# A change to a kernel

A Trainium2 kernel in Tile for eight cores. Each change is traced through the code before it is run; then its result is given, and at the end why.

## The inputs

From the reference program:

~~~python
D_MODEL = 1024
BATCH = 1
SEQ = 256
DEPTH = 2
N_META = 16
MIX_WIDTH = 512
N_BRANCH = 3
N_Q_HEADS = 8
N_KV_HEADS = 2
HEAD_DIM = 64
Q_GROUP = N_Q_HEADS // N_KV_HEADS
WINDOW = 128
BLOCK = 128
ROPE_THETA = 10000.0
SSM_GROUP_SIZE = 16
SSM_GROUPS = MIX_WIDTH // SSM_GROUP_SIZE
SSM_STATE = 64
DT_MIN = 1e-3
DT_MAX = 1e-1
POOL_WINDOWS = (2, 4, 8, 16)
POOL_GROUP = MIX_WIDTH // len(POOL_WINDOWS)
D_FF = 4 * D_MODEL
EPS = 1e-6
NEG_INF = -1e30
Q_W = N_Q_HEADS * HEAD_DIM
KV_W = N_KV_HEADS * HEAD_DIM
OFF_Q = 0
OFF_K = OFF_Q + Q_W
OFF_V = OFF_K + KV_W
OFF_SSM = OFF_V + KV_W
OFF_POOL = OFF_SSM + MIX_WIDTH
OFF_GATE = OFF_POOL + MIX_WIDTH
D_IN = OFF_GATE + N_BRANCH * D_MODEL
kernel_name = "hybrid_gated_swa_s5_pool_encoder"
~~~

The reference program's inputs, by name, type and shape, before any split over the cores:

~~~text
x: bfloat16 [1, 256, 1024]
meta_tokens: bfloat16 [16, 1024]
norm_mix: bfloat16 [2, 1024]
w_in: bfloat16 [2, 1024, 4864]
attn_sink: bfloat16 [2, 8]
ssm_lam_re: bfloat16 [2, 2, 32, 64]
ssm_lam_im: bfloat16 [2, 2, 32, 64]
ssm_log_dt: bfloat16 [2, 2, 32]
ssm_b_re: bfloat16 [2, 2, 32, 64, 16]
ssm_b_im: bfloat16 [2, 2, 32, 64, 16]
ssm_c_re: bfloat16 [2, 2, 32, 16, 64]
ssm_c_im: bfloat16 [2, 2, 32, 16, 64]
ssm_d: bfloat16 [2, 512]
ssm_glu_w: bfloat16 [2, 512, 512]
ssm_glu_b: bfloat16 [2, 512]
pool_w: bfloat16 [2, 4, 128, 128]
pool_scale: bfloat16 [2, 512]
w_branch: bfloat16 [2, 3, 512, 1024]
w_out: bfloat16 [2, 1024, 1024]
norm_mlp: bfloat16 [2, 1024]
w_up: bfloat16 [2, 1024, 4096]
w_down: bfloat16 [2, 4096, 1024]
norm_final: bfloat16 [1024]
~~~

## The kernel

This version passes the check below. Parts that the changes do not touch are left out, as marked.

~~~python
import numpy as np
import ml_dtypes
import concourse.bass as bass
from concourse import mybir
BF = mybir.dt.bfloat16
F32 = mybir.dt.float32
ALU = mybir.AluOpType
ACT = mybir.ActivationFunctionType
AX = mybir.AxisListType
D = 1024
L = 272
NTOK = 256
# ... lines 13 to 15 left out
CH = 34
T = 8
EPS = 1e-6
MAGIC = 12582912.0
def input_shard_spec():
    A = ("core_a", "core_b", "hbm")
    return {
# ... lines 23 to 37 left out
        "w_out": (None, None, A),
        "w_up": (None, None, A),
        "w_down": (None, None, A),
# ... lines 41 to 48 stand in the diff
    bwd = list(range(8, -1, -1)) + [0] + [1, 8]
    c0 = np.zeros((128, 64 + NP), np.float32)
# ... lines 51 to 54 left out
    ang = np.arange(L)[None, :] * inv[:, None]
    cos, sin = np.cos(ang), np.sin(ang)
    c64 = np.concatenate([cos, cos])
# ... lines 58 to 64 stand in the diff
        q = q0 + np.arange(128)
        ok = (np.abs(q[:, None] - k[None, :]) <= 128) | (k[None, :] < NM)
        mask[:, i, 1:] = np.where(ok, 0.0, -1e30)
    pb = np.zeros((8, 128, 3, L), np.float32)
    t = np.arange(L)
    s = np.arange(384)
    for r in range(8):
# ... lines 72 to 74 left out
        B = ((s[:, None] >= lo[None]) & (s[:, None] < hi[None])) / (hi - lo)[None].astype(np.float64)
        B = B - (s[:, None] == t[None])
        pb[r] = B.reshape(3, 128, L).transpose(1, 0, 2)
    return c0, rope.astype(bf), mask.astype(bf), pb.astype(bf)
def kernel(tc, ins, outs):
# ... lines 80 to 92 left out
    ):
        hg = [sb.tile([128, 8, L], BF, name="hg")] * 2
        sg = [sb.tile([8, 384], BF, name=f"sg{l}") for l in range(2)]
        yg = [[sb.tile([128, 4, L], BF, name=f"yg{c}") for c in range(3)]] * 2
# ... lines 97 to 103 left out
        A_ = nc.scalar
        c0 = sb.tile([128, 64 + NP], F32, name="c0")
        ident = c0[:, 0:64].bitcast(BF)
        idb = ident
        kvc = c0[:, 64:64 + 8 * NK].rearrange("p (a k) -> p a k", k=NK)
        stepc = c0[:, 64 + 8 * NK:]
        rope = sb.tile([128, 2, L], BF, name="rope")
        mask = sb.tile([128, 5, 273], BF, name="mask")
        pb = sb.tile([128, 3, L], BF, name="pb")
        xt = sb.tile([128, 2, 128], BF, name="xt")
# ... lines 114 to 116 left out
        ones = sb.tile([128, 128], BF, name="ones")
        Zs = sb.tile([64, 4, 240], BF, name="Zs")
# ... lines 119 to 141 stand in the diff
        for ci, nm in enumerate(("ssm_c_re", "ssm_c_im")):
            nc.gpsimd.dma_start(out=cnat[:, :, ci, :], in_=ins[nm].rearrange("l d g p n -> (d g p) l n"))
# ... lines 144 to 154 stand in the diff
        def load(dst, src):
            nc.sync.dma_start(out=dst, in_=src)
        def load_proj(l):
            w = W[l]
            wi = ins["w_in"][l].rearrange("(p j) n -> p j n", j=8)
            kv = (pid // 4) * 64
            load(w["U"][:], wi[:, :, bass.ds(pid * 64 + OFF_SSM, 64)])
            load(w["A"][:, :, 0:64], wi[:, :, bass.ds(pid * 64, 64)])
            load(w["A"][:, :, 64:128], wi[:, :, bass.ds(kv + OFF_K, 64)])
            if l == 0:
                load(rope[:], rope_d[:, :, :])
            load(w["VP"][:, :, 0:64], wi[:, :, bass.ds(kv + OFF_V, 64)])
            load(w["VP"][:, :, 64:128], wi[:, :, bass.ds(pid * 64 + OFF_POOL, 64)])
            if l == 0:
                load(dcol[:], ins["ssm_d"].rearrange("l (g p) -> p (l g)", p=16))
                load(skb[:], ins["attn_sink"].rearrange("l o -> o l").partition_broadcast(128).rearrange("p o l -> p (o l)"))
                load(mask[:, 0:3], mask_d[:, 0:3, :])
# ... lines 172 to 186 stand in the diff
            load(w["out"][:], ins["w_out"][l].rearrange("(p j) n -> p j n", j=8))
            if l == 0:
# ... lines 189 to 193 left out
        def load_dn(l, hf):
            gate(W[l]["dn"][0:1, 4 * hf, 0, 0:1])
# ... lines 196 to 201 stand in the diff
            v.memset(sg[l][:, L:], 1.0)
        X = sb.tile([128, 2, 4, CH + 1], BF, name="X")
# ... lines 204 to 206 left out
        def mm(out, lhsT, rhs, start, stop, skip=False):
            nc.tensor.matmul(out, lhsT, rhs, start=start, stop=stop, skip_group_check=skip)
        def warm(src, n):
            wp = pacc.tile([128, 512], F32, name="wp", tag="acc")
            for _ in range(n):
# ... lines 212 to 288 stand in the diff
            e.memset(d0[:, :, :, 0:1], 0.0)
            SSM[l]["d0"] = d0
# ... lines 291 to 311 stand in the diff
            def k1(t_):
                return t_[:, :, 10:11].rearrange("p a b -> p (a b)")
            nre = sb.tile([128, 8], F32, name="nre")
            fre = sb.tile([128, 8], F32, name="fre")
            fim = sb.tile([128, 8], F32, name="fim")
# ... lines 317 to 326 stand in the diff
            v.tensor_tensor(fim[:], fim[:], den[:], ALU.mult)
            bbb = [sb.tile([128, 8, 16], BF, name=f"bbb{c}") for c in range(2)]
# ... lines 329 to 336 left out
            v.tensor_tensor(bbb[1][:], tb[2][:], tb[3][:], ALU.add)
            R["bbb"] = bbb
# ... lines 339 to 350 stand in the diff
            id5 = ident.rearrange("k (d q g p) -> k g d q p", d=2, q=2, g=2)
            for g2 in range(2):
                for c in range(2):
                    mm(ctp[g2 * 64:(g2 + 1) * 64, c].rearrange("n (d q) p -> n d q p", d=2),
                       cnat[:, l, c, :], id5[:, g2], True, True)
            ct = sb.tile([128, 2, 4, 16], BF, name="ct", tag="ct")
            ctn = sb.tile([128, 4, 16], BF, name="ctn", tag="ctn")
            A_.copy(ct[:], ctp[:])
            A_.mul(ctn[:], ctp[:, 1], -1.0)
            SSM[l]["ct"] = (ct[:, 0], ct[:, 1], ctn[:])
# ... lines 361 to 366 left out
        def emit_G(l, c, e, nm):
            S = SSM[l]
            if "G" not in S:
                S["G"] = [sb.tile([128, 4, 10, 16], BF, name=f"G{i}", tag=f"G{i}") for i in range(2)]
            E, (c0_, c1_, cn) = S["E"], S["ct"]
            sh = [128, 4, 10, 16]
            if c == 0:
                combine(e, S["G"][0], E[0][:], E[1][:], c0_, c1_, ALU.subtract, 10, sh, nm)
            else:
                combine(e, S["G"][1], E[0][:], E[1][:], cn, c0_, ALU.subtract, 10, sh, nm)
        def emit_H(l):
            S = SSM[l]
            H = [sb.tile([128, 4, 8, 16], BF, name=f"H{i}", tag=f"H{i}") for i in range(2)]
            S["H"] = H
            sh = [128, 4, 8, 16]
# ... lines 382 to 385 left out
        def emit_m1(l):
            S = SSM[l]
            m1p = pt.tile([128, 4, 2, 128], BF, name="m1p", tag="pt")
            for c in range(2):
# ... lines 390 to 396 stand in the diff
                            dcol[:, l * 4:l * 4 + 4].unsqueeze(2).to_broadcast([16, 4, 16]), ALU.mult)
            SSM[l]["dd"] = dd
        def emit_taps(l):
            S = SSM[l]
            bbb, Gt, dd, c0_ = R["bbb"], S["G"], S["dd"], l * 4
            tap = sb.tile([16, 4, 240], BF, name="tap", tag="tap")
            tps = [ps.tile([16, 2, 240], F32, name=f"tp{gg}", tag="tb" if gg else "mm", **({"bufs": 1} if gg else {}))
                   for gg in range(2)]
            for q in range(2):
                for d in range(2):
                    for c in range(2):
                        for gg in range(2):
                            rows = slice(gg * 64, gg * 64 + 64)
                            cols = slice(112, 240) if d == 0 else slice(0, 128)
                            mm(tps[gg][:, q, cols], bbb[c][rows, c0_ + 2 * d + q, :],
                               Gt[c][rows, 2 * d + q, 1:9, :].rearrange("p a b -> p (a b)"),
                               start=(d == 0 and c == 0 and q == 0), stop=False, skip=True)
            for gg in range(2):
# ... lines 415 to 448 stand in the diff
        with tc.collective(replica_groups=G8, shared_outs=shared, sems=25) as cc:
            si = [0]
            def gather(dst, src, pat):
                sem = cc.sems[si[0]]
                si[0] += 1
                inc = cc.remote_dma_broadcast_einops(dst, src, remote_sem=sem, repeat=pat,
                                                      sizes={"j": dst.shape[1]} if " j " in pat else None)
                cc.wait_inc(sem, inc, acquire=[dst])
            def send_h(hf, gain, dst, nm, n):
                hb = sb.tile([128, L], BF, name="hb" + nm, tag="hb")
# ... lines 459 to 470 left out
            alloc_weights(1)
            load_proj(0)
# ... lines 473 to 521 stand in the diff
                    mm(rp[:, 0:CH], ow[:, 112 - 16 * s:240 - 16 * s], sg[l][:, s:L:8], s == 0, s == 7)
                mm(rp[:, CH:CH + L], ones[0:8, :], sg[l][:, 0:L], True, True)
                for i in range(3):
                    mm(rp[:, CH + L + i:CH + L + i + 1], sg[l][:, i * 128:(i + 1) * 128], ones[0:8, 0:1], True, True)
                rl = sb.tile([128, NR], F32, name="rl", tag="rl")
# ... lines 527 to 564 stand in the diff
                        q = sgm % 2
                        for g2 in range(2):
                            rhs = U[:, q * 2 + g2, :]
# ... lines 568 to 576 stand in the diff
                v.tensor_tensor(T1[:], Sp[:], S["cos"], ALU.mult)
# ... lines 578 to 585 stand in the diff
                v.tensor_tensor_scan(fl(Z), fl(S["d0"]), fl(Wt), 0.0, ALU.mult, ALU.add)
                T3 = sb.tile(sh, BF, name="T3", tag="T1")
                T4 = sb.tile(sh, BF, name="T4", tag="T2")
# ... lines 589 to 596 stand in the diff
                        mm(Yp[g2][:, q], S["KT"][:, 2 * q + g2], U[:, 2 * q + g2, :], q == 0, False, skip=True)
                for q in range(2):
                    for d in range(2):
                        for c in range(2):
                            for g2 in range(2):
# ... lines 602 to 605 left out
                                mm(Yp[g2][:, q], S["G"][c][rows, sgm, k0:k0 + 8, :].rearrange("p a b -> p (a b)"), rhs,
                                   False, q == 1 and d == 1 and c == 1, skip=True)
                zc = sb.tile([128, 4, CH], BF, name="zc", tag="zc")
# ... lines 609 to 622 stand in the diff
                        mm(zp[:, t::8], Fs[:, t, 48 - 16 * g:112 - 16 * g], zc[:, g, :],
                           t == 0 and g == 0, t == 7 and g == 3, skip=True)
                zT = sb.tile([64, L], BF, name="zT", tag="zT")
# ... lines 626 to 655 stand in the diff
                    gp = ps.tile([128, L], F32, name="g_ps", tag="mm")
                    for j in range(8):
                        mm(gp[:, 0:n], w["Gt"][:, c, j, :], HG[:, j, t0:L], j == 0, j == 7)
                    gs = sb.tile([128, L], F32, name=f"gs{c}", tag=f"gm{c}")
                    v.tensor_tensor(gs[:, 0:n], gp[:, 0:n], rbc[:, t0:L], ALU.mult)
# ... lines 661 to 684 stand in the diff
                    mm(op[:, 0:n], vp[0:nk, kk, 0:64], pts[0:nk, kk, 0:n], kk == 0, kk == 2)
# ... lines 686 to 693 stand in the diff
                    gp = ps.tile([128, L], F32, name="gl_ps", tag="mm")
# ... lines 695 to 700 left out
                def branch(c, rhs, wt):
                    bp = ps.tile([128, L], F32, name="br_ps", tag="mm")
                    for j in range(4):
                        mm(bp[:, 0:n], wt[:, j, :], rhs[:, j, 0:n], j == 0, j == 3)
# ... lines 705 to 710 stand in the diff
                m0 = branch(0, yg[l][0], w["br"][:, 0])
# ... lines 712 to 725 left out
                hb = send_h(hm[:, 0:n], gcol[:, 2 + l:3 + l], hmg[l][:, :, 0:n], f"m{l}", n)
# ... lines 727 to 740 left out
                def up_chunk(jj):
# ... lines 742 to 746 left out
                    aa = sb.tile([128, L], BF, name=f"aa{jj}", tag=f"aa{jj}")
# ... lines 748 to 750 left out
                if l == 0:
                    emit_rang(1)
# ... lines 753 to 759 stand in the diff
                    r2 = sb.tile([128, L], F32, name="r2", tag="sinr")
                    A_.activation(r2l[:], r2p[:], ACT.Ln, scale=1.0 / D)
                    A_.activation(r2[:], r2l[:], ACT.Exp, scale=-1.0)
# ... lines 763 to 779 stand in the diff
                    v.tensor_tensor(h[:], dm[:], hm[:], ALU.add)
                    hb = send_h(h[:], gcol[:, 1:2], hg[1][:], "1", L)
                    send_ss(h[:], sg[1][:, 0:L], "1", L)
# ... lines 783 to 789 stand in the diff
                    r2p = ps.tile([128, 2], F32, name="r2p", tag="mm")
# ... lines 791 to 812 left out
                    v.tensor_reduce(sst[:], fin[:, :, 256:258].rearrange("p r t -> p t r"), axis=AX.X, op=ALU.add)
                    v.tensor_scalar(sst[:], sst[:], 1.0 / D, EPS, ALU.mult, ALU.add)
# ... lines 815 to 820 stand in the diff
~~~

## The check

Each version is built for the chip and then run in the instruction-level simulator with its race detector on. The run must end, and the outputs must be finite and agree with the reference within bounds. A version can fail by a data race, a semaphore race, a deadlock, NaN or inf, wrong values, a read of memory that it has not written, or a refusal by the build. The simulator fills memory that was never written with NaN and refuses most reads of bytes that still belong to an earlier tile. Tile gives a tile its slot at its first write; tiles of one tag take their slots in the order in which the code first writes them, while other ready work may be reordered; a deadlock over slots is found when the kernel is built.

## Change 1, to the kernel above

~~~diff
--- before.py
+++ after.py
@@ -41,8 +41,7 @@
     }
 NK = 12
 NP = 8 * NK + CH
-TW = 128
-M_ALL = 3 * 273
+TWO_PI = 6.28318
 def _constants():
     bf = ml_dtypes.bfloat16
     fwd = [0] + list(range(9)) + [1, 8]
@@ -58,7 +57,7 @@
     s64 = np.concatenate([-sin, sin])
     rope = np.zeros((128, 2, L), np.float32)
     rope[:, 0] = np.concatenate([c64 * 0.125, c64])
-    rope[:, 1] = np.concatenate([s64 * 0.125, s64])
+    rope[:, 1] = np.concatenate([-s64 * 0.125, -s64])
     mask = np.zeros((128, 5, 273), np.float32)
     k = np.arange(L)
     for i, q0 in enumerate((0, 128, 256, 16, 144)):
@@ -119,23 +118,24 @@
         Fs = sb.tile([128, 8, 112], BF, name="Fs")
         ow = sb.tile([8, 240], BF, name="ow")
         idf = sb.tile([128, 128], F32, name="idf")
-        lamr = sb.tile([128, 8], BF, name="lamr")
-        lami = sb.tile([128, 8], BF, name="lami")
-        ldt = sb.tile([128, 8], BF, name="ldt")
+        lam = sb.tile([16, 3, 64], BF, name="lam")
+        ldn = sb.tile([16, 1], BF, name="ldn")
+        lams = sb.tile([128, 2, 8], F32, name="lams")
+        lamr, lami = lams[:, 0], lams[:, 1]
+        perm = sb.tile([128, 128], BF, name="perm")
+        hpi = sb.tile([128, 1], F32, name="hpi")
         bre = sb.tile([128, 8, 16], BF, name="bre")
         bim = sb.tile([128, 8, 16], BF, name="bim")
         cnat = sb.tile([128, 2, 2, 64], BF, name="cnat")
         dcol = sb.tile([16, 8], BF, name="dcol")
         skb = sb.tile([128, 2], BF, name="skb")
-        A_.dma_start(out=xt[:], in_=ins["x"][0].rearrange("(i p) c -> p i c", p=128))
+        nc.sync.dma_start(out=xt[:], in_=ins["x"][0].rearrange("(i p) c -> p i c", p=128))
+        A_.dma_start(out=ldn[:], in_=ins["ssm_log_dt"].rearrange("l d g -> (l d g)").unsqueeze(1))
         nc.sync.dma_start(out=c0[:], in_=c0_d[:, :])
-        for g in range(2):
-            A_.dma_start(out=ldt[g * 64:(g + 1) * 64, :],
-                         in_=ins["ssm_log_dt"].rearrange("l d (q g) -> g (l d q)", q=2)[g:g + 1, :].partition_broadcast(64))
+        A_.dma_start(out=lam[:, 0, :], in_=ins["ssm_lam_re"].rearrange("l d g n -> (l d g) n"))
+        A_.dma_start(out=lam[:, 1, :], in_=ins["ssm_lam_im"].rearrange("l d g n -> (l d g) n"))
         nc.sync.dma_start(out=mt[:], in_=ins["meta_tokens"][:, :])
-        A_.dma_start(out=lami[:], in_=ins["ssm_lam_im"].rearrange("l d (q g) n -> (g n) (l d q)", q=2))
         nc.sync.dma_start(out=gcol[:, 0:2], in_=ins["norm_mix"].rearrange("l p -> p l"))
-        A_.dma_start(out=lamr[:], in_=ins["ssm_lam_re"].rearrange("l d (q g) n -> (g n) (l d q)", q=2))
         pid = nc.sync.partition_id()
         nc.gpsimd.dma_start(out=bre[:], in_=ins["ssm_b_re"].rearrange("l d (q g) n p -> (g n) (l d q) p", q=2))
         nc.gpsimd.dma_start(out=bim[:], in_=ins["ssm_b_im"].rearrange("l d (q g) n p -> (g n) (l d q) p", q=2))
@@ -144,11 +144,11 @@
         W = {}
         def alloc_weights(l):
             w = {}
-            for nm, shape in (("U", [128, 8, 64]), ("A", [128, 8, 128]), ("B", [128, 8, 128]), ("VP", [128, 8, 128]),
+            for nm, shape in (("U", [128, 8, 64]), ("A", [128, 8, 128]), ("VP", [128, 8, 128]),
                               ("Gt", [128, 3, 8, 128]), ("b2", [128, 4, 128]), ("pw", [128, 4, 128]), ("psc", [128, 4]),
                               ("br", [128, 2, 4, 128]), ("glu", [128, 4, 512]), ("gb", [128, 4]), ("out", [128, 8, 128]),
                               ("up", [128, 8, 512]), ("dn", [128, 8, 4, 128]), ("br2", [128, 4, 128])):
-                w[nm] = sb.tile(shape, BF, name=f"w{nm}{l}", tag=f"w{nm}" if nm in ("b2", "pw", "B", "br2") else f"w{nm}{l}")
+                w[nm] = sb.tile(shape, BF, name=f"w{nm}{l}", tag=f"w{nm}" if nm in ("b2", "pw", "br2") else f"w{nm}{l}")
             W[l] = w
         def gate(ap):
             v.memset(ap, 0.0)
@@ -172,15 +172,18 @@
                 load(pb[:], pb_d[bass.ds(pid, 1), :, :, :].rearrange("o p i t -> (o p) i t"))
             else:
                 load(mask[:, 3:5], mask_d[:, 3:5, :])
+        def load_pw(l):
+            w = W[l]
+            load(w["pw"][:], ins["pool_w"][l].rearrange("g p n -> p g n"))
+            load(w["b2"][:], ins["w_branch"][l, 2].rearrange("(g p) n -> p g n", p=128))
+            load(w["psc"][:], ins["pool_scale"][l].rearrange("(g p) -> p g", p=128))
         def load_mix(l):
             w = W[l]
             wi = ins["w_in"][l].rearrange("(p j) n -> p j n", j=8)
-            for c in (2, 0, 1):
+            for c in (2, 1, 0):
                 load(w["Gt"][:, c], wi[:, :, bass.ds(pid * 128 + (OFF_GATE + c * D), 128)])
-                if c == 2:
-                    load(w["pw"][:], ins["pool_w"][l].rearrange("g p n -> p g n"))
-                    load(w["b2"][:], ins["w_branch"][l, 2].rearrange("(g p) n -> p g n", p=128))
-                    load(w["psc"][:], ins["pool_scale"][l].rearrange("(g p) -> p g", p=128))
+                if c == 2 and l == 0:
+                    load_pw(l)
             load(w["gb"][:], ins["ssm_glu_b"][l].rearrange("(p j) -> p j", j=4))
             load(w["glu"][:], ins["ssm_glu_w"][l].rearrange("(p j) n -> p j n", j=4))
             load(w["br"][:], ins["w_branch"][l, 0:2].rearrange("c (p j) n -> p c j n", j=4))
@@ -196,6 +199,7 @@
             load(W[l]["dn"][:, 4 * hf:4 * hf + 4],
                  ins["w_down"][l].rearrange("(r p j) n -> p r j n", r=8, j=4)[:, 4 * hf:4 * hf + 4])
         v.memset(ones[:], 1.0)
+        v.memset(hpi[:], float(np.pi / 2))
         v.memset(ow[:], 0.0)
         v.memset(ow[:, 112:128], 1.0)
         for l in range(2):
@@ -212,77 +216,66 @@
                 mm(wp[:, 0:src.shape[-1]], ones[:], src, True, True, skip=True)
         def preload(name):
             A_.preload_act_table_set(name)
-        PI2_HI = float(np.float32(6.28125))
-        PI2_LO = float(np.float32(2 * np.pi - 6.28125))
-        def reduce_angle(x, shape, nm):
-            n = sb.tile(shape, F32, name=nm + "_n")
-            v.tensor_scalar(n[:], x[:], float(1 / (2 * np.pi)), MAGIC, ALU.mult, ALU.add)
-            v.tensor_scalar(n[:], n[:], MAGIC, None, ALU.subtract)
-            v.scalar_tensor_tensor(x[:], n[:], -PI2_HI, x[:], ALU.mult, ALU.add)
-            v.scalar_tensor_tensor(x[:], n[:], -PI2_LO, x[:], ALU.mult, ALU.add)
         R = {}
+        def fold_turns(e, x, shape, nm):
+            n = sb.tile(shape, F32, name=nm + "_n", tag=nm + "_n")
+            e.tensor_scalar(n[:], x[:], MAGIC, MAGIC, ALU.add, ALU.subtract)
+            e.tensor_tensor(x[:], x[:], n[:], ALU.subtract)
+        def emit_lam():
+            v.tensor_copy(lam[:, 2, :], ldn[:, 0:1].to_broadcast([16, 64]))
+            lamp = ps.tile([128, 3, 8], F32, name="lamp", tag="mm")
+            for ci in (2, 0, 1):
+                for g2 in range(2):
+                    mm(lamp[g2 * 64:(g2 + 1) * 64, ci, :], lam[:, ci, :], ident[0:16, g2:16:2], True, True, skip=True)
+            R["lamp"] = lamp
         def emit_dt():
+            lamp = R["lamp"]
             dt_ = sb.tile([128, 8], F32, name="dt_")
             a_ = sb.tile([128, 8], F32, name="a_")
             th = sb.tile([128, 8], F32, name="th")
-            A_.activation(dt_[:], ldt[:], ACT.Exp)
-            v.tensor_tensor(th[:], lami[:], dt_[:], ALU.mult)
-            v.tensor_tensor(a_[:], lamr[:], dt_[:], ALU.mult)
-            reduce_angle(v, th, [128, 8], "th")
-            R.update(th=th, a=a_)
-        def reduce_angle(eng, x, shape, nm):
-            n = sb.tile(shape, F32, name=nm + "_n", tag=nm + "_n")
-            eng.tensor_scalar(n[:], x[:], float(1 / (2 * np.pi)), MAGIC, ALU.mult, ALU.add)
-            eng.tensor_scalar(n[:], n[:], MAGIC, None, ALU.subtract)
-            eng.scalar_tensor_tensor(x[:], n[:], -PI2_HI, x[:], ALU.mult, ALU.add)
-            eng.scalar_tensor_tensor(x[:], n[:], -PI2_LO, x[:], ALU.mult, ALU.add)
+            A_.activation(dt_[:], lamp[:, 2], ACT.Exp)
+            v.tensor_tensor(a_[:], lamp[:, 0], dt_[:], ALU.mult)
+            v.scalar_tensor_tensor(th[:], lamp[:, 1], float(1 / (2 * np.pi)), dt_[:], ALU.mult, ALU.mult)
+            sh = [128, 8, NK]
+            ka = sb.tile(sh, F32, name="ka")
+            v.tensor_tensor(ka[:], a_[:].unsqueeze(2).to_broadcast(sh), kvc, ALU.mult)
+            fold_turns(v, th, [128, 8], "th")
+            mag = sb.tile(sh, F32, name="mag")
+            A_.activation(mag[:], ka[:], ACT.Exp)
+            R.update(th=th, mag=mag)
         def emit_angles():
             sh = [128, 8, NK]
-            ka = sb.tile(sh, F32, name="ka")
             ang = sb.tile(sh, F32, name="ang")
-            v.tensor_tensor(ka[:], R["a"][:].unsqueeze(2).to_broadcast(sh), kvc, ALU.mult)
-            mag = sb.tile(sh, F32, name="mag")
-            A_.activation(mag[:], ka[:], ACT.Exp)
-            preload("silu_and_others")
             v.tensor_tensor(ang[:], R["th"][:].unsqueeze(2).to_broadcast(sh), kvc, ALU.mult)
-            reduce_angle(v, ang, sh, "ang")
-            v.tensor_scalar(ang[:], ang[:], 3.14159, -3.14159, ALU.min, ALU.max)
+            fold_turns(v, ang, sh, "ang")
+            R["ang"] = ang
+        def sin_cos(x, sn, cs, ab):
+            A_.activation(ab, x, ACT.Abs)
+            A_.activation(sn, x, ACT.Sin, scale=TWO_PI)
+            A_.activation(cs, ab, ACT.Sin, scale=-TWO_PI, bias=hpi[:])
+        def emit_sins():
+            sh = [128, 8, NK]
+            ab = sb.tile(sh, F32, name="ab")
             sn = sb.tile(sh, F32, name="sn")
-            s2 = sb.tile(sh, F32, name="s2")
-            A_.activation(s2[:], ang[:], ACT.Sin, scale=0.5)
-            A_.activation(sn[:], ang[:], ACT.Sin)
-            R.update(mag=mag, sn=sn, s2=s2)
+            cs = sb.tile(sh, F32, name="cs")
+            sin_cos(R["ang"][:], sn[:], cs[:], ab[:])
+            R.update(sn=sn, cs=cs)
         def emit_rang(l):
             sh = [128, 4, CH]
             rang = sb.tile(sh, F32, name="rang", tag="rang")
             nc.gpsimd.tensor_tensor(rang[:], R["th"][:, l * 4:l * 4 + 4].unsqueeze(2).to_broadcast(sh),
                                     stepc.unsqueeze(1).to_broadcast(sh), ALU.mult)
-            n = sb.tile(sh, F32, name="rang_n", tag="rang_n")
-            g = nc.gpsimd
-            g.tensor_scalar(n[:], rang[:], float(1 / (2 * np.pi)), MAGIC, ALU.mult, ALU.add)
-            g.tensor_scalar(n[:], n[:], MAGIC, PI2_HI, ALU.subtract, ALU.mult)
-            g.tensor_tensor(rang[:], rang[:], n[:], ALU.subtract)
-            g.tensor_scalar(n[:], n[:], float(PI2_LO / PI2_HI), None, ALU.mult)
-            g.tensor_tensor(rang[:], rang[:], n[:], ALU.subtract)
-            g.tensor_scalar(rang[:], rang[:], 3.14159, -3.14159, ALU.min, ALU.max)
+            fold_turns(nc.gpsimd, rang, sh, "rang")
             R[f"rang{l}"] = rang
-        def emit_rot_sin(l):
-            rsn = sb.tile([128, 4, CH], F32, name="rsn", tag="rsn")
-            rs2 = sb.tile([128, 4, CH], F32, name="rs2", tag="rs2")
-            A_.activation(rsn[:], R[f"rang{l}"][:], ACT.Sin)
-            A_.activation(rs2[:], R[f"rang{l}"][:], ACT.Sin, scale=0.5)
-            R[f"rsn{l}"], R[f"rs2{l}"] = rsn, rs2
-        def emit_rot(l, e):
-            S = SSM[l]
-            rsn, rs2 = R[f"rsn{l}"], R[f"rs2{l}"]
+        def emit_rot(l):
+            rang = R[f"rang{l}"]
+            rab = sb.tile([128, 4, CH], F32, name="rab", tag="rab")
             rcs = sb.tile([128, 4, CH], BF, name="rcs", tag="rcs")
             rsin = sb.tile([128, 2, 4, CH], BF, name="rsin", tag="rsin")
-            e.tensor_tensor(rs2[:], rs2[:], rs2[:], ALU.mult)
-            e.tensor_scalar(rcs[:], rs2[:], -2.0, 1.0, ALU.mult, ALU.add)
-            e.tensor_scalar(rsin[:, 0], rsn[:], -1.0, None, ALU.mult)
-            e.tensor_copy(rsin[:, 1], rsn[:])
-            S["cos"] = rcs[:].unsqueeze(1).to_broadcast([128, 2, 4, CH])
-            S["sin"] = rsin
+            sin_cos(rang[:], rsin[:, 1], rcs[:], rab[:])
+            A_.activation(rsin[:, 0], rang[:], ACT.Sin, scale=-TWO_PI)
+            SSM[l]["cos"] = rcs[:].unsqueeze(1).to_broadcast([128, 2, 4, CH])
+            SSM[l]["sin"] = rsin
         def emit_d0(l, e):
             d0 = sb.tile([128, 2, 4, CH], F32, name="rd0", tag="rd0")
             e.tensor_copy(d0[:], R["mag"][:, l * 4:l * 4 + 4, 11:12].unsqueeze(1).to_broadcast([128, 2, 4, CH]))
@@ -291,21 +284,18 @@
         def emit_den():
             den = sb.tile([128, 8], F32, name="den")
             tmp8 = sb.tile([128, 8], F32, name="tmp8")
-            v.tensor_tensor(den[:], lamr[:], lamr[:], ALU.mult)
-            v.tensor_tensor(tmp8[:], lami[:], lami[:], ALU.mult)
+            v.tensor_copy(lams[:], R["lamp"][:, 0:2])
+            v.tensor_tensor(den[:], lamr, lamr, ALU.mult)
+            v.tensor_tensor(tmp8[:], lami, lami, ALU.mult)
             v.tensor_tensor(den[:], den[:], tmp8[:], ALU.add)
             v.reciprocal(den[:], den[:])
             R["den"] = den
         def emit_powers():
             sh = [128, 8, NK]
-            cs = sb.tile(sh, F32, name="cs")
             pr = sb.tile(sh, F32, name="pr")
             pi = sb.tile(sh, F32, name="pi")
-            s2, mag = R["s2"], R["mag"]
-            v.tensor_tensor(s2[:], s2[:], s2[:], ALU.mult)
-            v.tensor_tensor(pi[:], mag[:], R["sn"][:], ALU.mult)
-            v.tensor_scalar(cs[:], s2[:], -2.0, 1.0, ALU.mult, ALU.add)
-            v.tensor_tensor(pr[:], mag[:], cs[:], ALU.mult)
+            v.tensor_tensor(pi[:], R["mag"][:], R["sn"][:], ALU.mult)
+            v.tensor_tensor(pr[:], R["mag"][:], R["cs"][:], ALU.mult)
             R.update(pr=pr, pi=pi)
         def emit_bbar():
             pr, pi, den = R["pr"], R["pi"], R["den"]
@@ -317,10 +307,10 @@
             tmp8 = sb.tile([128, 8], F32, name="tmp8b")
             tmp9 = sb.tile([128, 8], F32, name="tmp9b")
             v.tensor_scalar(nre[:], k1(pr), -1.0, None, ALU.add)
-            v.tensor_tensor(tmp8[:], k1(pi), lami[:], ALU.mult)
-            v.tensor_tensor(fim[:], k1(pi), lamr[:], ALU.mult)
-            v.tensor_tensor(fre[:], nre[:], lamr[:], ALU.mult)
-            v.tensor_tensor(tmp9[:], nre[:], lami[:], ALU.mult)
+            v.tensor_tensor(tmp8[:], k1(pi), lami, ALU.mult)
+            v.tensor_tensor(fim[:], k1(pi), lamr, ALU.mult)
+            v.tensor_tensor(fre[:], nre[:], lamr, ALU.mult)
+            v.tensor_tensor(tmp9[:], nre[:], lami, ALU.mult)
             v.tensor_tensor(fre[:], fre[:], tmp8[:], ALU.add)
             v.tensor_tensor(fim[:], fim[:], tmp9[:], ALU.subtract)
             v.tensor_tensor(fre[:], fre[:], den[:], ALU.mult)
@@ -339,12 +329,8 @@
         SSM = [{}, {}]
         def emit_E(l):
             E = [sb.tile([128, 4, 10, 16], BF, name=f"E{c}", tag=f"E{c}") for c in range(2)]
-            for c, src in enumerate((R["pr"], R["pi"])):
-                sb_ = src[:, l * 4:l * 4 + 4, 0:10].unsqueeze(3).to_broadcast([128, 4, 10, 16])
-                if c == 0:
-                    A_.copy(E[c][:], sb_)
-                else:
-                    v.tensor_copy(E[c][:], sb_)
+            for c, src in ((1, R["pi"]), (0, R["pr"])):
+                A_.copy(E[c][:], src[:, l * 4:l * 4 + 4, 0:10].unsqueeze(3).to_broadcast([128, 4, 10, 16]))
             SSM[l]["E"] = E
         def emit_ct(l):
             ctp = ps.tile([128, 2, 4, 16], F32, name="ctp", tag="tb", bufs=1)
@@ -390,7 +376,8 @@
                 for sgm in range(4):
                     nc.tensor.transpose(m1p[:, sgm, c], S["H"][c][:, sgm].rearrange("p a b -> p (a b)"), idb)
             S["M1"] = sb.tile([128, 4, 2, 128], BF, name="M1", tag="M1")
-            A_.copy(S["M1"][:], m1p[:])
+            A_.copy(S["M1"][:, 0:2], m1p[:, 0:2])
+            v.tensor_copy(S["M1"][:, 2:4], m1p[:, 2:4])
         def emit_dd(l):
             dd = sb.tile([16, 4, 16], BF, name="dd", tag="dd")
             v.tensor_tensor(dd[:], ident[0:16, 0:16].unsqueeze(1).to_broadcast([16, 4, 16]),
@@ -415,34 +402,30 @@
                 for q in range(2):
                     mm(tps[gg][:, q, 112:128], dd[:, q * 2 + gg, :], ident[0:16, 0:16], start=False, stop=(q == 1), skip=True)
             A_.copy(tap[:, 0::2], tps[0][:])
-            v.tensor_copy(tap[:, 1::2], tps[1][:])
+            A_.copy(tap[:, 1::2], tps[1][:])
             S["tap"] = tap
         def emit_kt(l):
             S = SSM[l]
             ktp = ps.tile([128, 4, 128], F32, name="ktp", tag="tb", bufs=1)
-            for g in range(4):
-                for s in range(8):
-                    mm(ktp[:, g], Zs[0:16, 0, 112 - 16 * s:240 - 16 * s],
-                       S["tap"][:, g, (7 - s) * 16:(7 - s) * 16 + 128], start=(s == 0), stop=(s == 7))
+            for s in range(8):
+                mm(ktp[:], Zs[0:16, 0, 112 - 16 * s:240 - 16 * s],
+                   S["tap"][:, :, (7 - s) * 16:(7 - s) * 16 + 128], start=(s == 0), stop=(s == 7))
             S["KT"] = sb.tile([128, 4, 128], BF, name="KT", tag="KT")
             A_.copy(S["KT"][:], ktp[:])
-        def half_swap(l, e):
-            w = W[l]
-            e.tensor_copy(w["B"][:].rearrange("p j (a h d) -> p (j a) h d", a=2, h=2),
-                          w["A"][:].rearrange("p j (a h d) -> p (j a) h d", a=2, h=2)[:, :, ::-1, :])
         def pool_weights(l):
             w = W[l]
             pwp = pt.tile([128, 4, 128], BF, name="pwp", tag="pt")
             for g in range(4):
                 nc.tensor.transpose(pwp[:, g], w["pw"][:, g], idb)
             pwt = sb.tile([128, 4, 128], BF, name="pwt", tag="pwt")
-            A_.copy(pwt[:], pwp[:])
-            b2s = sb.tile([128, 4, 128], BF, name="b2s", tag="b2s")
-            nc.gpsimd.tensor_tensor(b2s[:], w["b2"][:], w["psc"][:].unsqueeze(2).to_broadcast([128, 4, 128]), ALU.mult)
+            pscf = sb.tile([128, 4], F32, name="pscf", tag="pscf")
+            A_.copy(pscf[:], w["psc"][:])
+            for g in range(4):
+                A_.activation(pwt[:, g], pwp[:, g], ACT.Copy, scale=pscf[:, g:g + 1])
             w2p = ps.tile([128, 4, 128], F32, name="w2p", tag="tb", bufs=1)
             for j in range(4):
                 for g in range(4):
-                    mm(w2p[g * 32:(g + 1) * 32, j], pwt[:, g, j::4], b2s[:, g], start=True, stop=True)
+                    mm(w2p[g * 32:(g + 1) * 32, j], pwt[:, g, j::4], w["b2"][:, g], start=True, stop=True)
             A_.copy(w["br2"][:], w2p[:])
             w["gbh"] = sb.tile([128, 4], F32, name="wgbh", tag="wgbh")
             v.tensor_scalar(w["gbh"][:], w["gb"][:], 0.5, None, ALU.mult)
@@ -473,49 +456,50 @@
             load_mix(0)
             preload("natural_log_exp_and_others")
             warm(ones[:], 16)
+            emit_lam()
             hps = pt.tile([128, L], BF, name="hps", tag="pt")
             nc.tensor.transpose(hps[:, 0:16], mt[:], ident[0:16, 0:16])
             for i in range(2):
                 nc.tensor.transpose(hps[:, 16 + i * 128:144 + i * 128], xt[:, i, :], idb)
+            emit_dt()
+            preload("silu_and_others")
             hb = send_h(hps[:], gcol[:, 0:1], hg[0][:], "0", L)
-            emit_dt()
-            emit_ct(0)
-            warm(hb[:], 4)
             emit_angles()
             send_ss(hps[:], sg[0][:, 0:L], "0", L)
+            emit_rang(0)
+            emit_d0(0, nc.gpsimd)
+            emit_ct(0)
             h = sb.tile([128, L], F32, name="h_in", tag="hA")
-            A_.copy(h[:], hps[:])
-            emit_rang(0)
+            emit_sins()
             emit_den()
-            emit_d0(0, v)
             v.tensor_copy(Zs[:, :, 112:128], ident[0:64, 0:64].rearrange("k (g p) -> k g p", g=4))
             v.tensor_copy(Fs[:, :, 48:64], ident.rearrange("k (g p) -> k g p", g=8))
+            warm(hb[:], 9)
             emit_powers()
             emit_E(0)
-            emit_rot_sin(0)
-            preload("natural_log_exp_and_others")
+            emit_rot(0)
+            A_.copy(h[:], hps[:])
             emit_G(0, 0, nc.gpsimd, "P")
             emit_bbar()
             emit_H(0)
-            half_swap(0, v)
-            emit_G(0, 1, v, "H")
-            emit_rot(0, nc.gpsimd)
-            emit_dd(0)
+            nc.gpsimd.tensor_copy(perm[:].rearrange("k (a h d) -> k a h d", a=2, h=2),
+                                  ident.rearrange("k (a h d) -> k a h d", a=2, h=2)[:, :, ::-1, :])
             nc.gpsimd.tensor_copy(idf[:], ident)
-            for i in range(3):
-                nc.gpsimd.tensor_copy(mask[:, i, 0:1], skb[:, 0:1])
             for l in range(2):
                 w = W[l]
                 S = SSM[l]
                 HG = hg[l]
                 t0 = 0 if l == 0 else NM
                 n = L - t0
-                warm(hb[:, 0:L], 10)
+                if l == 1:
+                    warm(hb[:, 0:L], 10)
                 up_ = ps.tile([64, L], F32, name="u_ps", tag="mm")
                 for j in range(8):
                     mm(up_[:], w["U"][:, j, :], HG[:, j, :], j == 0, j == 7)
                 uT = sb.tile([64, L], BF, name="uT", tag="uT")
                 A_.copy(uT[:], up_[:])
+                if l == 0:
+                    preload("natural_log_exp_and_others")
                 NR = CH + L + 3
                 rp = ps.tile([128, NR], F32, name="rp", tag="mm")
                 for s in range(8):
@@ -527,38 +511,26 @@
                 rr_ = sb.tile([128, NR], F32, name="rr_", tag="rr_")
                 A_.activation(rl[:], rp[:], ACT.Ln, scale=1.0 / D)
                 A_.activation(rr_[:], rl[:], ACT.Exp, scale=-0.5)
-                preload("gelu_and_others")
                 rch = rr_[:, 0:CH].unsqueeze(1).to_broadcast([128, 4, CH])
                 rbc = rr_[:, CH:CH + L]
                 Up = ps.tile([128, 4, CH], F32, name="U_ps", tag="mm")
+                ap_ = ps.tile([128, L], F32, name="a_ps", tag="mm")
+                for j in range(4):
+                    mm(ap_[:], w["A"][:, j, :], HG[:, j, :], j == 0, False)
                 for g in range(4):
                     for s in range(8):
                         mm(Up[:, g], Zs[:, g, 112 - 16 * s:240 - 16 * s], uT[:, s::8], s == 0, s == 7)
                 U = sb.tile([128, 4, CH], BF, name="U", tag="U")
                 v.tensor_tensor(U[:], Up[:], rch, ALU.mult)
-                ap_ = ps.tile([128, L], F32, name="a_ps", tag="mm")
-                for j in range(8):
-                    mm(ap_[:], w["A"][:, j, :], HG[:, j, :], j == 0, j == 7)
-                cosr = sb.tile([128, L], F32, name="cosr", tag="cosr")
-                sinr = sb.tile([128, L], F32, name="sinr", tag="sinr")
-                nc.gpsimd.tensor_tensor(cosr[:], rope[:, 0], rbc, ALU.mult)
-                nc.gpsimd.tensor_tensor(sinr[:], rope[:, 1], rbc, ALU.mult)
-                def proj_b():
-                    bp_ = ps.tile([128, L], F32, name="b_ps", tag="mm")
-                    for j in range(8):
-                        mm(bp_[:], w["B"][:, j, :], HG[:, j, :], j == 0, j == 7)
-                    return bp_
-                def proj_v():
-                    vpp = ps.tile([128, 3, 128], F32, name="vpp", tag="mm")
-                    for i in range(3):
-                        m_ = 128 if i < 2 else 16
-                        for j in range(8):
-                            mm(vpp[0:m_, i, :], HG[:, j, i * 128:i * 128 + m_], w["VP"][:, j, :], j == 0, j == 7)
-                    return vpp
-                if l == 0:
-                    bp_ = proj_b()
-                    vpp = proj_v()
+                for j in range(4, 8):
+                    mm(ap_[:], w["A"][:, j, :], HG[:, j, :], False, j == 7)
+                if l == 0:
+                    emit_G(0, 1, v, "H")
+                    emit_dd(0)
                     emit_m1(0)
+                apb = sb.tile([128, L], BF, name="apb", tag="apb")
+                A_.copy(apb[:], ap_[:])
+                preload("gelu_and_others")
                 Sp = ps.tile([128, 2, 4, CH], F32, name="S_ps", tag="mm")
                 for c in range(2):
                     for sgm in range(4):
@@ -568,9 +540,32 @@
                             if sgm >= 2:
                                 rhs = rhs[:, ::-1]
                             mm(Sp[g2 * 64:g2 * 64 + 64, c, sgm], S["M1"][:, sgm, c, g2 * 64:g2 * 64 + 64], rhs, True, True)
-                if l == 1:
-                    bp_ = proj_b()
-                    vpp = proj_v()
+                if l == 0:
+                    emit_taps(0)
+                vpp = ps.tile([128, 3, 128], F32, name="vpp", tag="mm")
+                for i in range(3):
+                    m_ = 128 if i < 2 else 16
+                    for j in range(8):
+                        mm(vpp[0:m_, i, :], HG[:, j, i * 128:i * 128 + m_], w["VP"][:, j, :], j == 0, j == 7)
+                    if l == 0 and i == 0:
+                        emit_kt(0)
+                vp = sb.tile([128, 3, 128], BF, name="vp", tag="vp")
+                for i in range(3):
+                    m_ = 128 if i < 2 else 16
+                    A_.activation(vp[0:m_, i, :], vpp[0:m_, i, :], ACT.Copy, scale=rr_[0:m_, CH + L + i:CH + L + i + 1])
+                cosr = sb.tile([128, L], F32, name="cosr", tag="cosr")
+                sinr = sb.tile([128, L], F32, name="sinr", tag="sinr")
+                t1 = sb.tile([128, L], BF, name="t1", tag="t1")
+                t2 = sb.tile([128, L], BF, name="t2", tag="t2")
+                qT = sb.tile([64, L], BF, name="qT", tag="qT")
+                kT = sb.tile([64, L], BF, name="kT", tag="kT")
+                nc.gpsimd.tensor_tensor(cosr[:], rope[:, 0], rbc, ALU.mult)
+                nc.gpsimd.tensor_tensor(sinr[:], rope[:, 1], rbc, ALU.mult)
+                nc.gpsimd.tensor_tensor(t1[:], apb[:], cosr[:], ALU.mult)
+                nc.gpsimd.tensor_tensor(t2[:], apb[:], sinr[:], ALU.mult)
+                if l == 0:
+                    for i in range(3):
+                        nc.gpsimd.tensor_copy(mask[:, i, 0:1], skb[:, 0:1])
                 sh = [128, 2, 4, CH]
                 T1 = sb.tile(sh, BF, name="T1", tag="T1")
                 T2 = sb.tile(sh, BF, name="T2", tag="T2")
@@ -578,8 +573,6 @@
                 v.tensor_tensor(T2[:], Sp[:], S["sin"][:], ALU.mult)
                 Wt = sb.tile(sh, BF, name="Wt", tag="Wt")
                 v.tensor_tensor(Wt[:], T1[:], T2[:, ::-1], ALU.add)
-                if l == 0:
-                    emit_taps(0)
                 Z = sb.tile(sh, BF, name="Z", tag="Z")
                 def fl(t_):
                     return t_[:].rearrange("p a b c -> p (a b c)")
@@ -589,8 +582,21 @@
                 v.tensor_tensor(T3[:], Z[:], S["cos"], ALU.mult)
                 v.tensor_tensor(T4[:], Z[:], S["sin"][:], ALU.mult)
                 v.tensor_tensor(X[:, :, :, 1:CH + 1], T3[:], T4[:, ::-1], ALU.subtract)
-                if l == 0:
-                    emit_kt(0)
+                qk = ps.tile([128, L], F32, name="qk", tag="mm")
+                mm(qk[:], idb, t1[:], True, False)
+                mm(qk[:], perm[:], t2[:], False, True)
+                A_.copy(kT[:], qk[64:128, :])
+                A_.copy(qT[:], qk[0:64, :])
+                def pool_feats():
+                    pp = ps.tile([64, L], F32, name="pp", tag="mm")
+                    for i in range(3):
+                        m_ = 128 if i < 2 else 16
+                        mm(pp[:, 0:n], vp[0:m_, i, 64:128], pb[0:m_, i, t0:L], i == 0, i == 2)
+                    pf = sb.tile([64, L], BF, name="pf", tag="pf")
+                    A_.mul(pf[:, 0:n], pp[:, 0:n], 2.0)
+                    gather(yg[l][2][:, :, 0:n], pf[:, 0:n], "R (p j) f -> S (R p) j f")
+                if l == 1:
+                    pool_feats()
                 Yp = [ps.tile([128, 2, CH], F32, name=f"Y{g2}", tag="mm") for g2 in range(2)]
                 for g2 in range(2):
                     for q in range(2):
@@ -609,14 +615,18 @@
                 for g2 in range(2):
                     A_.activation(zc[:, g2::2], Yp[g2][:], ACT.Gelu)
                 preload("exp_and_others")
-                t1 = sb.tile([128, L], BF, name="t1", tag="t1")
-                t2 = sb.tile([128, L], BF, name="t2", tag="t2")
-                qT = sb.tile([64, L], BF, name="qT", tag="qT")
-                kT = sb.tile([64, L], BF, name="kT", tag="kT")
-                v.tensor_tensor(t1[:], ap_[:], cosr[:], ALU.mult)
-                v.tensor_tensor(t2[:], bp_[:], sinr[:], ALU.mult)
-                v.tensor_tensor(kT[:], t1[64:128, :], t2[64:128, :], ALU.add)
-                v.tensor_tensor(qT[:], t1[0:64, :], t2[0:64, :], ALU.add)
+                qt = [(0, 0, 128), (1, 128, 128), (2, 256, 16)] if l == 0 else [(3, 16, 128), (4, 144, 128)]
+                scs, Ps, sms, Pn, nms = [], [], [], [], []
+                for i, q0, m_ in qt:
+                    sc = ps.tile([128, 273], F32, name="sc", tag="mm")
+                    mm(sc[0:m_, :], ident[0:m_, 0:m_], mask[0:m_, i, :], True, False, skip=True)
+                    mm(sc[0:m_, 1:273], qT[:, q0:q0 + m_], kT[:], False, True, skip=True)
+                    scs.append(sc)
+                for k_, (i, q0, m_) in enumerate(qt):
+                    nmx = sb.tile([128, 1], F32, name=f"nmx{k_}", tag=f"nmx{k_}")
+                    junk = sb.tile([128, 273], BF, name=f"junk{k_}", tag="junk")
+                    v.tensor_scalar(junk[0:m_, :], scs[k_][0:m_, :], -1.0, None, ALU.mult, ALU.min, accum_out=nmx[0:m_, :])
+                    nms.append(nmx)
                 zp = ps.tile([64, L], F32, name="z_ps", tag="mm")
                 for t in range(8):
                     for g in range(4):
@@ -626,30 +636,15 @@
                 v.tensor_copy(zT[:], zp[:])
                 gather(yg[l][1][:], zT[:], "R (p j) f -> S (R p) j f")
                 load_up(l)
-                vp = sb.tile([128, 3, 128], BF, name="vp", tag="vp")
-                for i in range(3):
-                    m_ = 128 if i < 2 else 16
-                    A_.activation(vp[0:m_, i, :], vpp[0:m_, i, :], ACT.Copy, scale=rr_[0:m_, CH + L + i:CH + L + i + 1])
-                qt = [(0, 0, 128), (1, 128, 128), (2, 256, 16)] if l == 0 else [(3, 16, 128), (4, 144, 128)]
-                scs, Ps, sms, Pn = [], [], [], []
-                for i, q0, m_ in qt:
-                    sc = ps.tile([128, 273], F32, name="sc", tag="mm")
-                    mm(sc[0:m_, :], ident[0:m_, 0:m_], mask[0:m_, i, :], True, False, skip=True)
-                    mm(sc[0:m_, 1:273], qT[:, q0:q0 + m_], kT[:], False, True, skip=True)
-                    scs.append(sc)
+                if l == 0:
+                    pool_feats()
                 for k_, (i, q0, m_) in enumerate(qt):
-                    nmx = sb.tile([128, 1], F32, name=f"nmx{k_}", tag=f"nmx{k_}")
-                    junk = sb.tile([128, 273], BF, name=f"junk{k_}", tag="junk")
-                    v.tensor_scalar(junk[0:m_, :], scs[k_][0:m_, :], -1.0, None, ALU.mult, ALU.min, accum_out=nmx[0:m_, :])
                     P = sb.tile([128, 273], BF, name=f"P{k_}", tag=f"P{k_}")
                     sm = sb.tile([128, 1], F32, name=f"sm{k_}", tag=f"sm{k_}")
-                    A_.activation(P[0:m_, :], scs[k_][0:m_, :], ACT.Exp, bias=nmx[0:m_, :], accum_out=sm[0:m_, :])
-                    Ps.append(P)
-                    sms.append(sm)
-                for k_, (i, q0, m_) in enumerate(qt):
-                    v.reciprocal(sms[k_][0:m_, :], sms[k_][0:m_, :])
+                    A_.activation(P[0:m_, :], scs[k_][0:m_, :], ACT.Exp, bias=nms[k_][0:m_, :], accum_out=sm[0:m_, :])
+                    v.reciprocal(sm[0:m_, :], sm[0:m_, :])
                     pn = sb.tile([128, L], BF, name=f"Pn{k_}", tag=f"Pn{k_}")
-                    v.tensor_scalar(pn[0:m_, :], Ps[k_][0:m_, 1:273], sms[k_][0:m_, :], None, ALU.mult)
+                    v.tensor_scalar(pn[0:m_, :], P[0:m_, 1:273], sm[0:m_, :], None, ALU.mult)
                     Pn.append(pn)
                 tg = {}
                 def gate_c(c):
@@ -661,24 +656,17 @@
                     tg[c] = sb.tile([128, L], BF, name=f"tg{c}", tag=f"tg{c}")
                     A_.activation(tg[c][:, 0:n], gs[:, 0:n], ACT.Tanh, scale=0.5)
                 gate_c(2)
-                pp = ps.tile([64, L], F32, name="pp", tag="mm")
-                for i in range(3):
-                    m_ = 128 if i < 2 else 16
-                    mm(pp[:, 0:n], vp[0:m_, i, 64:128], pb[0:m_, i, t0:L], i == 0, i == 2)
-                pf = sb.tile([64, L], BF, name="pf", tag="pf")
-                A_.mul(pf[:, 0:n], pp[:, 0:n], 2.0)
-                gather(yg[l][2][:, :, 0:n], pf[:, 0:n], "R (p j) f -> S (R p) j f")
-                gate_c(0)
                 ptp = pt.tile([128, 3, L], BF, name="ptp", tag="pt")
                 pts = sb.tile([128, 3, L], BF, name="pts", tag="pts")
-                for kk in range(3):
-                    nk = 128 if kk < 2 else 16
-                    for k_, (i, q0, m_) in enumerate(qt):
+                for k_, (i, q0, m_) in enumerate(qt):
+                    for kk in range(3):
+                        nk = 128 if kk < 2 else 16
                         nc.tensor.transpose(ptp[0:nk, kk, q0 - t0:q0 - t0 + m_], Pn[k_][0:m_, kk * 128:kk * 128 + nk],
                                             ident[0:m_, 0:m_])
                 v.tensor_copy(pts[:, 0, 0:n], ptp[:, 0, 0:n])
                 A_.copy(pts[:, 1, 0:n], ptp[:, 1, 0:n])
                 v.tensor_copy(pts[0:16, 2, 0:n], ptp[0:16, 2, 0:n])
+                gate_c(1)
                 op = ps.tile([64, L], F32, name="o_ps", tag="mm")
                 for kk in range(3):
                     nk = 128 if kk < 2 else 16
@@ -686,8 +674,8 @@
                 oT = sb.tile([64, L], BF, name="oT", tag="oT")
                 v.tensor_scalar(oT[:, 0:n], op[:, 0:n], 2.0, None, ALU.mult)
                 gather(yg[l][0][:, :, 0:n], oT[:, 0:n], "R (p j) f -> S (R p) j f")
-                pool_weights(l)
-                gate_c(1)
+                if l == 0:
+                    pool_weights(0)
                 yz = yg[l][1]
                 ys = sb.tile([128, 4, L], BF, name="ys", tag="ys")
                 for jj in range(4):
@@ -705,6 +693,7 @@
                     m = sb.tile([128, L], F32, name=f"m{c}", tag=f"gm{c}")
                     v.scalar_tensor_tensor(m[:, 0:n], tg[c][:, 0:n], 1.0, bp[:, 0:n], ALU.add, ALU.mult)
                     return m
+                gate_c(0)
                 m2 = branch(2, yg[l][2], w["br2"])
                 m1 = branch(1, ys, w["br"][:, 1])
                 v.tensor_tensor(m2[:, 0:n], m1[:, 0:n], m2[:, 0:n], ALU.add)
@@ -753,7 +742,6 @@
                 for jj in range(4):
                     aa = up_chunk(jj)
                 if l == 0:
-                    load_proj(1) if False else None
                     r2p = ps.tile([128, L], F32, name="r2p", tag="mm")
                     mm(r2p[:], ones[0:8, :], smg[l][:], True, True)
                     r2l = sb.tile([128, L], F32, name="r2l", tag="cosr")
@@ -763,17 +751,18 @@
                     preload("silu_and_others")
                     gate(W[1]["U"][0:1, 0, 0:1])
                     load_proj(1)
+                    load_pw(1)
                     emit_taps(1)
-                    emit_rot_sin(1)
+                    emit_rot(1)
                     preload("natural_log_exp_and_others")
                     emit_d0(1, v)
-                    emit_rot(1, v)
                     dp = pacc.tile([128, L], F32, name="dn_ps", tag="acc")
                     for jj in range(4):
                         for r in range(8):
                             mm(dp[:], w["dn"][:, r, jj, :], ag[l][jj][:, r, :], jj == 0 and r == 0, jj == 3 and r == 7)
                         if jj == 0:
                             emit_kt(1)
+                            pool_weights(1)
                     dm = sb.tile([128, L], F32, name="dm", tag="rl")
                     v.tensor_tensor(dm[:], dp[:], r2[:], ALU.mult)
                     h = sb.tile([128, L], F32, name="h1", tag="hA")
@@ -783,7 +772,6 @@
                     gate(W[1]["Gt"][0:1, 2, 0, 0:1])
                     load_mix(1)
                     nc.sync.dma_start(out=gfb[:], in_=ins["norm_final"][:].unsqueeze(0).partition_broadcast(128))
-                    half_swap(1, v)
                     for i in range(2):
                         nc.gpsimd.tensor_copy(mask[:, 3 + i, 0:1], skb[:, 1:2])
                 else:
@@ -815,6 +803,6 @@
                     A_.activation(sst[:], sst[:], ACT.Ln)
                     A_.activation(sst[:], sst[:], ACT.Exp, scale=-0.5)
                     for i in range(2):
-                        ot = sb.tile([128, 8, 128], BF, name=f"ot{i}", tag=f"aa{i}" if False else f"ot{i}")
+                        ot = sb.tile([128, 8, 128], BF, name=f"ot{i}", tag=f"ot{i}")
                         v.tensor_scalar(ot[:], fin[:, :, i * 128:(i + 1) * 128], sst[:, i:i + 1], None, ALU.mult)
                         nc.sync.dma_start(out=outs[0][0, i * 128:(i + 1) * 128, :].rearrange("t (r c) -> t r c", r=8), in_=ot[:])
~~~

### Trace

1. Hunks, in order.
- Constants: `TW` and `M_ALL` go, `TWO_PI = 6.28318` comes; `rope[:, 1]` changes sign.
- Inputs: `lamr/lami/ldt` become `lam`, `ldn`, `lams`; `perm` and `hpi` are added; DMA queues move.
- `alloc_weights`: `"B"` goes.
- `load_pw(l)` is split out of `load_mix`, which calls it only for `l == 0`.
- `hpi` memset.
- Angles are held in turns: `fold_turns`, `emit_lam` (PSUM tag "mm"), `emit_dt`, `sin_cos`, `emit_rot`.
- `emit_den`, `emit_powers`, `emit_bbar` read the `lams` views and `cs`.
- `emit_E`, `emit_m1`, `emit_taps` move copies; `emit_kt` merges four groups into one.
- `half_swap` goes; `pool_weights` scales `pwt` through `pscf`.
- Prologue reordered.
- Layer body: `ap_` split in two, `apb`, `t1/t2` on GpSimd, `qk` through `perm`, `pool_feats`, softmax and gates reordered.
- `pool_weights(0)` only under `l == 0`.
- Layer-0 tail: `load_pw(1)`, `emit_rot(1)`, `pool_weights(1)`; `half_swap(1, v)` goes.
- `ot` tag cleaned up.

2. Does the sign of `rope[:, 1]` match the new rotation? `perm[k, m]` is 1 where k is m with its 32-wide halves swapped, so `mm(qk[:], perm[:], t2[:], False, True)` adds a[swap m]·sin[swap m]. The old form was a[swap m]·s64[m]. `s64 = np.concatenate([-sin, sin])` gives s64[swap m] = -s64[m], and the table is now `-s64`. The 0.125 is constant over rows 0..63, which the swap keeps together. Values agree.

3. Does `emit_lam` give the old layout? Rows of `lam` are (l d g), with 2·2·4 = 16. `ident[0:16, g2:16:2]` selects row 2k+g2 for k = 0..7, so `lamp[g2*64 + n, ci, k]` is lam of (l d q) = k, g = g2. First trip ci=2, g2=0 uses rows 0,2,..,14; last trip ci=1, g2=1 uses rows 1,3,..,15. This equals `"l d (q g) n -> (g n) (l d q)"`. Each matmul is a complete single group; the Trainium skill's PSUM page says `first_mm` clears bits and leaves data, so earlier columns survive. `lam[:, 2, :]` is written by `tensor_copy` from `ldn` before use. `lams` is written in `emit_den`, ahead of `emit_bbar`.

4. Are the angles still right? `th` = lami·dt/(2π), and `fold_turns` subtracts the rounded value, leaving at most 0.5 turn. `Sin` then sees at most 3.14159. The cosine sees π/2 − 6.28318·|x|, within ±π/2, and equals cos. `hpi` is memset before. `rsin[:, 0]` is −sin and `rsin[:, 1]` is sin, as before. `mag` still comes from `a_·kvc`. Closed.

5. Does `emit_kt` break accumulation? `ktp[:]` is 4·128 = 512 fp32, exactly one 2 KiB bank; the moving operand has 512 columns. s=0 starts and s=7 stops the one group. The sum per g is unchanged.

6. Does splitting `ap_` lose a partial sum? j=0 starts and j=4..7 continue with start False. `Up` between them is a separate PSUM tile, and two live tiles do not share a bank, so its starts do not clear `ap_`'s bits. `apb` is copied to SBUF before GpSimd reads it, so GpSimd never touches PSUM.

7. Is `pool_weights` scaling equivalent? `pwt[:, g]` has the pool output channel on partitions after the transpose, and `psc` is "(g p) -> p g" on that same channel. Scaling `pwt` instead of `b2` gives the same product. `pscf` is an SBUF fp32 [128, 1] scale, written just before.

8. Does the earlier layer-1 `pool_feats` overwrite `yg[l][2]`, shared by `* 2`, on a peer still reading it for layer 0? Layer 1 starts after `hg[1]` has arrived from all cores, and each core sends that from `h`, which depends on its layer-0 branches. The old reads are done.

9. `load_pw(1)` and `pool_weights(1)` now run in the layer-0 tail. The tags "pw", "b2" and "br2" are shared between layers. Layer 0 last reads `pw` and `b2` in `pool_weights(0)` and `br2` in `branch(2, yg[l][2], w["br2"])`, all earlier in the code. The `load_pw(1)` loads are issued before `pool_weights(1)`, so `pw`, `b2` and `psc` of layer 1 have writers.

10. What else does `pool_weights(1)` read? Its context tail is `v.tensor_scalar(w["gbh"][:], w["gb"][:], 0.5, None, ALU.mult)`. So `W[1]["gb"]` is read too. Who has written it by then? `load_pw` loads three names: `pw`, `b2`, `psc`. The printed writer is `load(w["gb"][:], ins["ssm_glu_b"][l].rearrange("(p j) -> p j", j=4))`, still inside `load_mix`.

11. Order for l = 0: jj=0 of the `dn` loop calls `emit_kt(1)` and `pool_weights(1)`; jj=1..3 follow; then `dm`, `h`, `send_h`, `send_ss`; then `gate(W[1]["Gt"][0:1, 2, 0, 0:1])` and only then `load_mix(1)`. The `gb` read is therefore traced before its only printed write. The tag is `f"w{nm}{l}"`, that is `wgb1`, because `gb` is not among `("b2", "pw", "br2")`. Layer 0's bias is in `wgb0`, so not even stale layer-0 data stands there.

12. Could Tile order the read after the later load? Dependencies follow traced accesses: the read comes first, so the later load would be a write after a read. No RAW edge exists, and the tile has had no first write to give it a slot. Before the change the call was `pool_weights(l)` in layer 1, after `load_mix(1)`, which explains why `gb` was in time there. Layer 0 stays good: `load_mix(0)` precedes `pool_weights(0)`.

13. Could omitted lines load `gb` of layer 1 earlier? The printed load inside `load_mix(l)` serves both layers, and `load_mix(1)` is still called later; nothing printed suggests a second writer.

14. Remaining places: `mask[:, i, 0:1]` is written on GpSimd in layer 0 before `sc` reads it. `vp` is written before `pool_feats` in both layers. `gate_c(0)` precedes `branch(0, ...)`. `HG`, `rr_` and `rbc` keep their writers. The slot count of tag "mm" is in left-out lines.

15. Weighing: rotation, angles, taps and pool scaling hold. The fault that holds on every schedule is `pool_weights(1)` reading `W[1]["gb"]` before `load_mix(1)` has written it. That is a read of a tile never written, expected to be refused as such, ahead of any NaN it would carry into `gbh`.

Verdict before the run: it reads memory that it has not written, or goes out of bounds (chance of passing: 4 in 100).

### Result

The version read memory that it had not written, or went out of bounds.

~~~text
concourse.bass_interp.WorkerFailure: Worker process crashed during simulation: 1 (exit code 1), 2 (exit code 1), 4 (exit code 1), 5 (exit code 1), 6 (exit code 1), 8 (exit code 1)
Worker 1 raised RuntimeError: Attempt to read data for sbuf tensor wgb1_195 (id: 68) accessed memory that's uninitialized
(The other workers' errors are in this exception's `raised`, and on stderr.)
~~~

## Trying a fix

Steps 10 to 12 hold. "wgb1_195" in the message is `W[1]["gb"]`, read for `gbh` by `pool_weights(1)` before `load_mix(1)` loads it. The load must precede that read in program order, so it belongs in `load_pw`, which precedes `pool_weights` in both layers.

~~~diff
--- before.py
+++ after.py
@@ -178,4 +178,5 @@
             load(w["b2"][:], ins["w_branch"][l, 2].rearrange("(g p) n -> p g n", p=128))
             load(w["psc"][:], ins["pool_scale"][l].rearrange("(g p) -> p g", p=128))
+            load(w["gb"][:], ins["ssm_glu_b"][l].rearrange("(p j) -> p j", j=4))
         def load_mix(l):
             w = W[l]
@@ -185,5 +186,4 @@
                 if c == 2 and l == 0:
                     load_pw(l)
-            load(w["gb"][:], ins["ssm_glu_b"][l].rearrange("(p j) -> p j", j=4))
             load(w["glu"][:], ins["ssm_glu_w"][l].rearrange("(p j) n -> p j n", j=4))
             load(w["br"][:], ins["w_branch"][l, 0:2].rearrange("c (p j) n -> p c j n", j=4))
~~~

With the load in `load_pw`, `wgb1` has a writer before `pool_weights(1)` reads it, and Tile makes that read wait. Each layer still loads its bias once, into its own tag, so no space or semaphore count changes. `wgbh` is shared, but layer 0 likely reads it last in its branches, before layer 1 rewrites it. The remaining risk is a later fault in layer 1 that the crash hid, such as a race. Chance of passing: 85 in 100.

The patched version passed the check.

The pass confirms that layer 1's bias is now written before `pool_weights(1)` reads it; the patched version was not run on a chip. It cures the fault: the read waits for a real load, and no part of the change is given up. By the code, a separate `gb` load beside `load_pw(1)` would do too (not run). The forecast's "likely reads it last" for `wgbh` rested on left-out lines; the pass agrees with it.

## Why change 1 failed

The rule comes from the code and the message: Tile derives dependencies in traced order, so a read traced before its first write cannot wait for it. In the first kernel `pool_weights(l)` ran inside each layer, after that layer's `load_mix`.

The result on a chip would likely be wrong (not run): by the code, `gbh` for layer 1 would be half of whatever bytes stood there.

The trace in hindsight. The forecast before the run was right. Step 10 decided it by asking what else `pool_weights(1)` reads, and step 11 by placing that read before `load_mix(1)`; both hold. Step 13 rested on left-out lines; the message settles that no earlier write reached the bytes read. Step 14 left the slot count of tag "mm" open: a deadlock over slots is found at the build, which the failing version got through, and the patched version, whose edits leave that tag alone, passed. That pass also fits the closings on rotation, angles, taps and pool scaling, in the simulator only.

To carry over. When a helper's call is moved ahead of a weight load, list every tile it reads, including side computations at its end, and check that each has a write traced before the new call. A partial loader split out for the move must cover those that nothing else has written by then, as `load_pw` does in the patched version, or the uncovered read must stay behind the full load.
